# A change to a kernel

A Trainium2 kernel in Tile. Each change is traced through the code before it is run; then its result is given, and at the end why.

## The inputs

From the reference program:

~~~python
D_MODEL = 1024
BATCH = 1
SEQ = 1024
DEPTH = 1
GRID_W = 64
NA_HEAD_DIM = 64
NA_WIDTH = D_MODEL // 2
NA_HEADS = NA_WIDTH // NA_HEAD_DIM
NA_KH = 8
NA_KW = 16
GLA_HEADS = 4
GLA_VAL_WIDTH = D_MODEL - NA_WIDTH
GLA_DV = GLA_VAL_WIDTH // GLA_HEADS
GLA_DK = GLA_DV // 2
GLA_KEY_WIDTH = GLA_HEADS * GLA_DK
GLA_GATE_RANK = 16
GLA_GATE_NORM = 16.0
GLA_CHUNK = 64
D_MIX = NA_WIDTH + GLA_VAL_WIDTH
D_FF = 4 * D_MODEL
IN_SPLITS = [NA_WIDTH, NA_WIDTH, NA_WIDTH,
             GLA_KEY_WIDTH, GLA_KEY_WIDTH, GLA_VAL_WIDTH, GLA_VAL_WIDTH,
             GLA_GATE_RANK, GLA_GATE_RANK]
D_IN = sum(IN_SPLITS)
EPS = 1e-6
kernel_name = "hybrid_natten_gla_encoder_block"
_drawn_inputs = setup_inputs
def setup_inputs(seed: int = 0) -> dict:
    key = jax.random.key(seed)
    ks = jax.random.split(key, 16)
    nrm = lambda k, shape, s: jax.random.normal(k, shape, jnp.float32) * s
    L = DEPTH
    return {
        "x": nrm(ks[0], (BATCH, SEQ, D_MODEL), 1.0),
        "ln_mix_g": 1.0 + nrm(ks[1], (L, D_MODEL), 0.02),
        "w_in": nrm(ks[2], (L, D_MODEL, D_IN), D_MODEL ** -0.5),
        "na_rpb": nrm(ks[3], (L, NA_HEADS, 2 * NA_KH - 1, 2 * NA_KW - 1), 0.02),
        "gla_gate_up_fwd": nrm(ks[4], (L, GLA_GATE_RANK, GLA_KEY_WIDTH), GLA_GATE_RANK ** -0.5),
        "gla_gate_bias_fwd": nrm(ks[5], (L, GLA_KEY_WIDTH), 0.1),
        "gla_gate_up_bwd": nrm(ks[6], (L, GLA_GATE_RANK, GLA_KEY_WIDTH), GLA_GATE_RANK ** -0.5),
        "gla_gate_bias_bwd": nrm(ks[7], (L, GLA_KEY_WIDTH), 0.1),
        "gla_norm_g": 1.0 + nrm(ks[8], (L, GLA_DV), 0.02),
        "w_out": nrm(ks[9], (L, D_MIX, D_MODEL), D_MIX ** -0.5),
        "ln_ff_g": 1.0 + nrm(ks[10], (L, D_MODEL), 0.02),
        "w_ff1": nrm(ks[11], (L, D_MODEL, D_FF), D_MODEL ** -0.5),
        "w_ff2": nrm(ks[12], (L, D_FF, D_MODEL), D_FF ** -0.5),
        "ln_final_g": 1.0 + nrm(ks[13], (D_MODEL,), 0.02),
    }
def setup_inputs(seed=0):
    import zlib
    import numpy as np
    out = dict(_drawn_inputs(seed))
    spreads = {}
    factors = {'ln_mix_g': 2.951,
     'na_rpb': 41.136,
     'gla_gate_bias_fwd': 4.035,
     'gla_gate_bias_bwd': 4.263,
     'gla_norm_g': 6.445,
     'ln_ff_g': 10.278,
     'ln_final_g': 7.498}
    for name, (base, spread) in spreads.items():
        noise = np.random.default_rng([zlib.crc32(name.encode()), seed]).standard_normal(out[name].shape)
        drawn = base * np.exp(spread * noise) if base else spread * noise
        out[name] = __import__('jax').numpy.asarray(drawn.astype(out[name].dtype))
    for name, factor in factors.items():
        out[name] = (out[name] * factor).astype(out[name].dtype)
    return out
~~~

## The kernel

This version passes the check below. Parts that the changes do not touch are left out, as marked.

~~~python
from contextlib import ExitStack
import numpy as np
import concourse.bass as bass
import concourse.tile as tile
from concourse import mybir
from concourse._compat import with_exitstack
from concourse.masks import make_identity
F32 = mybir.dt.float32
F32R = mybir.dt.float32r
U32 = mybir.dt.uint32
AF = mybir.ActivationFunctionType
ALU = mybir.AluOpType
PSUM = bass.MemoryType.PSUM
DRAM = bass.MemoryType.DRAM
P = 128
D = 1024
T = 1024
H = 512
NK = D // P
ROWS, COLS = 16, 64
NB = 8
CW = 8
NH = 8
GH = 4
CH = 64
NCH = T // CH
FF = 4096
FCH = 4
EPS = 1e-6
LNSH = 2.0 ** -44
NEG = -1.0e36
GLA_PRE = 11
# ... lines 33 to 44 stand in the diff
SOON_V = 50
NA_PRE = 8
NA_LATE = 4
NA_NEXT = 1
NA_FILL = (
    ((4, 1, 2), (1, 2, 1), (2, 3, 2), (1, 2, 2), (1, 0, 3), (2, 2, 2), (2, 4, 4), (1, 2, 1)),
    ((2, 2, 2), (2, 1, 3), (3, 3, 1), (2, 1, 3), (2, 1, 1), (2, 2, 2), (2, 2, 2), (1, 2, 2)),
    ((2, 2, 1), (1, 2, 3), (2, 3, 3), (2, 2, 2), (2, 0, 2), (2, 2, 1), (2, 2, 4), (0, 2, 2)),
    ((1, 1, 1), (1, 2, 1), (0, 5, 7), (0, 2, 5), (2, 1, 2), (2, 0, 1), (2, 1, 3), (2, 1, 12)),
)
WARM = 8
@with_exitstack
def block_kernel(ctx, tc, xT, g_mix, w_in, w_z, rpb, na_mask, gu, gb, g_gla, sel_f, sel_b,
                 rst, w_out, g_ff, w1, w2, g_fin, out):
    nc = tc.nc
    V, S, DMA, G = nc.vector, nc.scalar, nc.sync, nc.gpsimd
    L = "left"
    R = "right"
    pool = lambda name, side, bufs=1: tc.tile_pool(name=name, bufs=bufs, side=side)
    ps = ctx.enter_context(tc.tile_pool(name="ps", bufs=2, space=PSUM))
    dr = ctx.enter_context(tc.tile_pool(name="dr", bufs=1, space=DRAM))
    cst = ctx.enter_context(pool("cst", L))
    ctx.enter_context(pool("padl", L)).tile([P, 16], F32, tag="padl", name="padl")
    stg_stack = ExitStack()
    stg = stg_stack.enter_context(pool("stg", L, 2))
    ctx.enter_context(pool("padr", R)).tile([P, 24], F32, tag="padr", name="padr")
    def bank(tag, name):
        return ps.tile([P, H], F32, tag=tag, name=name)
# ... lines 73 to 82 left out
    for t, a in ((gff, g_ff), (gfin, g_fin), (ggla, g_gla), (gbs, gb)):
        G.dma_start(t, a)
# ... lines 85 to 89 left out
    G.tensor_scalar(gbn, gbs, -1.0, None, op0=ALU.mult)
# ... lines 91 to 99 left out
    class Fill:
        def __init__(self):
            self.gens, self.lates = [], []
        def add(self, gen, name=None):
            self.gens.append((gen, name))
        def later(self, steps, do, name):
            self.lates.append([steps, do, name])
        def step(self):
            try:
                next(self.gens[0][0])
            except StopIteration:
                self.gens.pop(0)
                return 0
            for t in self.lates:
                t[0] -= 1
            while self.lates and self.lates[0][0] <= 0:
                self.lates.pop(0)[1]()
            return 1
        def run(self, steps=1 << 30):
            while steps > 0 and self.gens:
                steps -= self.step()
        def at(self, table, *place):
            for i in place:
                table = table[i]
            self.run(table)
        def until(self, name):
            while any(n == name for _, n in self.gens):
                self.step()
            while any(t[2] == name for t in self.lates):
                self.lates.pop(0)[1]()
    def weights(block, eng=None):
# ... lines 131 to 141 stand in the diff
        wl = stg.tile([P, D], F32R, tag="wl", name="wl")
        for i in range(steps):
            c = slice(i * D // steps, (i + 1) * D // steps)
            S.copy(wh[:, c], wf[:, c])
            (eng or V).tensor_tensor(wl[:, c], wf[:, c], wh[:, c].bitcast(F32), op=ALU.subtract)
        return wh, wl
    def product(dst, w, xh, xl, ks=range(NK), woff=0, first=True, last=True):
        wh, wl = w
        for k in ks:
            a = wh[:, woff + k * P: woff + (k + 1) * P]
            b = wl[:, woff + k * P: woff + (k + 1) * P]
            h, l = xh(k), xl(k)
            PE.matmul(dst, a, h, start=first and k == ks[0], stop=False)
            PE.matmul(dst, a, l, start=False, stop=False)
            PE.matmul(dst, b, h, start=False, stop=last and k == ks[-1])
            yield
    def run(gen):
        for _ in gen:
            pass
    def rstd_from(v, scale, wk, tag, n, tmp=None, bufs=1, y=None, split=False):
        if y is None:
            y = wk.tile([P, n], F32, tag=tag + "y", name=tag + "y")
        t = wk.tile([P, n], F32, tag=tmp or tag + "t", name=tag + "t", bufs=bufs)
        S.activation(t, v, AF.Ln, bias=epsb, scale=scale * LNSH)
        S.activation(y, t, AF.Exp, bias=expb, scale=-0.5)
        u = wk.tile([P, n], F32, tag=tmp or tag + "u", name=tag + "u", bufs=bufs)
        if split:
            V.tensor_scalar(u, v, -0.5 * scale, -0.5 * EPS, op0=ALU.mult, op1=ALU.add)
        else:
            S.activation(u, v, AF.Identity, bias=epsn, scale=-0.5 * scale)
        S.activation(t, y, AF.Square)
        V.tensor_tensor(t, t, u, op=ALU.mult)
        V.scalar_tensor_tensor(y, t, 1.5, y, op0=ALU.add, op1=ALU.mult)
        return y
    yg_pool = ctx.enter_context(ExitStack())
    yg_p = yg_pool.enter_context(pool("yg", L))
    yg = [yg_p.tile([P, T], F32, tag=f"yg{h}", name=f"yg{h}") for h in range(GH)]
    n_stack = ExitStack()
    n_p = n_stack.enter_context(pool("nT", R))
    nh = n_p.tile([P, NK, T], F32R, tag="nh", name="nh")
    nl = n_p.tile([P, NK, T], F32R, tag="nl", name="nl")
    rms = n_p.tile([P, T], F32, tag="rms", name="rms")
    def proj_part(d, w, c0, n):
# ... lines 185 to 196 stand in the diff
    guh = g0.tile([P, GH * P], F32R, tag="guh", name="guh")
    gul = g0.tile([P, GH * P], F32R, tag="gul", name="gul")
    rsts = g0.tile([P, H], F32, tag="rsts", name="rsts")
    qd, kd = {}, {}
# ... lines 201 to 207 stand in the diff
                dst = dic[2 * g + i]
                a, b = (slice(0, 64), slice(64, 128))[::1 - 2 * i]
                V.scalar_tensor_tensor(dst[a, c], d[a, :], sc, rms[a, c], op0=ALU.mult, op1=ALU.mult)
                S.copy(dst[b, c], dst[a, c])
        return ev
    Q = 256
    with pool("x", R) as xp:
        xq, wf0 = [], []
        wzf = xp.tile([P, NK, 32], F32, tag="wzf", name="wzf")
        wz = xp.tile([P, NK, P], F32R, tag="wz", name="wz")
        V.memset(wz.bitcast(U32), 0)
        guf = xp.tile([P, GH * P], F32, tag="guf", name="guf")
        def load_x(q):
            xs = xp.tile([P, NK, Q], F32, tag="xs", name="xs", bufs=4)
            for k0, k1 in ((0, 2), (2, 4), (4, 6), (6, 8)) if q == 0 else ((0, 4), (4, 8)):
                DMA.dma_start(xs[:, k0:k1, :], xT[:, k0:k1, q * Q:(q + 1) * Q])
            xq.append(xs)
        def load_w(blk):
            wf = stg.tile([P, D], F32, tag="wf", name="wf")
            for c in (slice(0, D // 2), slice(D // 2, D)):
                DMA.dma_start(wf[:, c], w_in[blk, :, c])
            wf0.append(wf)
        def do_x(q):
            sl = slice(q * Q, (q + 1) * Q)
            xs = xq[q]
            for k in range(NK):
                S.activation(nh[:, k, sl], xs[:, k, :], AF.Copy, scale=gmix[:, k:k + 1])
                V.scalar_tensor_tensor(nl[:, k, sl], xs[:, k, :], gmix[:, k:k + 1],
                                       nh[:, k, sl].bitcast(F32), op0=ALU.mult, op1=ALU.subtract)
        def do_norm(q):
            sl = slice(q * Q, (q + 1) * Q)
            sq = xq[q]
            for k in range(0, NK, 4):
                if q < 2:
                    G.tensor_tensor(sq[:, k:k + 4, :], sq[:, k:k + 4, :], sq[:, k:k + 4, :], op=ALU.mult)
                else:
                    S.activation(sq[:, k:k + 4, :], sq[:, k:k + 4, :], AF.Square)
            V.tensor_tensor(sq[:, 0:4, :], sq[:, 0:4, :], sq[:, 4:8, :], op=ALU.add)
            V.tensor_tensor(sq[:, 0:2, :], sq[:, 0:2, :], sq[:, 2:4, :], op=ALU.add)
            V.tensor_tensor(sq[:, 0, :], sq[:, 0, :], sq[:, 1, :], op=ALU.add)
            v = bank("t", "ssq")
            PE.matmul(v[:, :Q], ones, sq[:, 0, :], start=True, stop=True)
            rstd_from(v[:, :Q], 1.0 / D, xp, "n", Q, y=rms[:, sl])
# ... lines 251 to 265 left out
        def qk_mm(bb, tag, w, q):
# ... lines 267 to 269 left out
            run(proj_part(bb[hf], w, q * Q, Q))
        warm = bank("mm", "warm")
        for _ in range(WARM):
# ... lines 273 to 285 left out
        w_q0 = split(wf0[0], steps=2)
        qk_mm(qb, "s", w_q0, 0)
        w_k0 = split(wf0[1], steps=2)
# ... lines 289 to 309 left out
        G.dma_start(guf, gu)
        G.dma_start(rsts, rst)
# ... lines 312 to 319 left out
    def na_proj(p, nm, parts, tmp):
        def ev(hf, d):
            t = tmp()
            with tc.high_priority(offset=SOON):
                V.tensor_tensor(t, d, rms[:, hf * H:(hf + 1) * H], op=ALU.mult)
            x = [perm(x, hf) for x in parts]
            for i in range(2):
                own, other = slice(i * 64, i * 64 + 64), slice(64 - i * 64, 128 - i * 64)
                ti, hi = nat(t[own, :]), x[i][own]
                S.copy(hi, ti)
                if nm == "k":
                    S.copy(x[i][other], ti)
                lo, eng = (x[2][own], V) if nm == "k" else (x[i][other], G)
                eng.tensor_tensor(lo, ti, hi.bitcast(F32), op=ALU.subtract)
        return proj({"q": 12, "k": 16}[nm] + p, ev)
    yn_p = yg_pool.enter_context(pool("yn", L))
    q0 = [yn_p.tile([P, T], F32R, tag=f"yn{2 + i}", name=f"q0{i}") for i in range(2)]
    rpb1 = dr.tile([CW, NH, 3, 31, CW], F32, tag="rpb1", name="rpb1")
    rpb2 = dr.tile([P, NH, 3, P], F32, tag="rpb2", name="rpb2")
    def bias_cols(cs):
        for c in cs:
            for dl in range(3):
                o = 8 * dl + 7 - c
                DMA.dma_start(rpb1[c, :, dl, :, :], rpb[:, :, o:o + CW])
    def bias_rows(rs):
        for r in rs:
# ... lines 346 to 352 stand in the diff
            vt = gp.tile([P, NCH // 2, P], F32, tag="vtok", name=f"vtok{h}", bufs=2)
            vtok[h] = vt
            def ev(hf, d):
                tmp = gp.tile([P, H], F32, tag="g1", name="vtmp", bufs=2)
                with tc.high_priority(offset=SOON):
                    V.tensor_tensor(tmp, d, rms[:, hf * H:(hf + 1) * H], op=ALU.mult)
                def transposes():
                    tb = bank("t", f"vt{h}_{hf}")
                    for i in range(4):
                        PE.transpose(tb[:, i * P:(i + 1) * P], tmp[:, i * P:(i + 1) * P], ident)
                    S.copy(vt[:, hf * 4:(hf + 1) * 4, :], tb.rearrange("p (a b) -> p a b", a=4))
                fill.later(GLA_LATE, transposes, ("v", h))
            yield from proj(4 + h, ev)
        def gla_r(h):
            def ev(hf, d):
                c = slice(hf * H, (hf + 1) * H)
                t = gp.tile([P, H], F32, tag="g0", name="rt", bufs=2)
                m = gp.tile([P, H], F32, tag="g1", name="rm", bufs=2)
                with tc.high_priority(offset=SOON):
                    V.tensor_tensor(m, d, rms[:, c], op=ALU.mult)
                S.activation(t, m, AF.Abs)
                S.activation(t, t, AF.Exp, scale=-1.0)
# ... lines 375 to 381 left out
                else:
                    gated.add((h, hf))
            return proj(8 + h, ev)
        def make_masks():
            selF = gp.tile([P, 1, P], F32, tag="selF", name="selF")
            selB = gp.tile([P, 1, P], F32, tag="selB", name="selB")
            G.dma_start(selF, sel_f)
            G.dma_start(selB, sel_b)
            asb = [gp.tile([P, 4, P], F32, tag=f"asb{i}", name=f"asb{i}") for i in range(2)]
            for a in asb:
                G.memset(a, 0.0)
            masks.extend([selF, selB, asb])
        def gla_gates(h, between=0):
            b = g0.tile([P, T], F32, tag="b", name=f"b{h}")
            for hf in range(2):
                c = slice(hf * H, (hf + 1) * H)
                go(hf * between)
                d = bank("s", f"la{h}_{hf}")
                PE.matmul(d, guh[:, h * P:(h + 1) * P], zT[:, c], start=True, stop=False)
                PE.matmul(d, gul[:, h * P:(h + 1) * P], zT[:, c], start=False, stop=True)
                t = gp.tile([P, H], F32, tag="g0", name="lt", bufs=2)
                m = gp.tile([P, H], F32, tag="g1", name="lm", bufs=2)
                S.activation(t, d, AF.Abs, bias=gbs[:, h:h + 1])
                S.activation(m, d, AF.Relu, bias=gbn[:, h:h + 1], scale=-1.0)
                S.activation(t, t, AF.Exp, scale=-1.0)
                S.activation(t, t, AF.Ln, bias=1.0)
                V.tensor_tensor(m, m, t, op=ALU.add)
                V.tensor_tensor_scan(b[0:64, c], rsts[0:64, :], m[0:64, :], 0.0,
                                     op0=ALU.mult, op1=ALU.add)
                V.tensor_tensor_scan(b[64:128, c][:, ::-1], rsts[64:128, ::-1], m[64:128, ::-1],
                                     0.0, op0=ALU.mult, op1=ALU.add)
            return b
        def gla_keys(h, b):
            b3 = b.rearrange("p (n c) -> p n c", c=CH)
            kD = g0.tile([P, T], F32, tag="kD", name=f"kD{h}")
            dec = gp.tile([P, NCH], F32, tag="dec", name=f"dec{h}", bufs=2)
            bl = gp.tile([P, NCH], F32, tag="bl", name=f"bl{h}")
            for (lo, hi, e) in ((0, 64, CH - 1), (64, 128, 0)):
                V.tensor_copy(bl[lo:hi, :], b3[lo:hi, :, e])
            S.activation(dec, bl, AF.Exp, scale=-1.0 / 16)
            V.tensor_tensor(kD.rearrange("p (n c) -> p n c", c=CH), b3,
                            bl.unsqueeze(2).to_broadcast([P, NCH, CH]), op=ALU.subtract)
            S.activation(kD, kD, AF.Exp, scale=1.0 / 16)
            V.tensor_tensor(kD, kD, kd[h], op=ALU.mult)
            qD = gp.tile([P, T], F32, tag="qD", name=f"qD{h}", bufs=2)
            kI = gp.tile([P, T], F32, tag="kI", name=f"kI{h}", bufs=2)
            S.activation(kI, b, AF.Exp, scale=1.0 / 16)
            V.tensor_tensor(kI, kI, kd[h], op=ALU.mult)
            S.activation(qD, b, AF.Exp, scale=-1.0 / 16)
            V.tensor_tensor(qD, qD, qd[h], op=ALU.mult)
            return dec, kD, qD, kI
        def gla_ktok(h, kD):
            kt = g0.tile([P, NCH // 2, P], F32, tag="kt", name=f"kt{h}", bufs=2)
            for hf in range(2):
                tb = bank("t", f"kt{h}_{hf}")
# ... lines 437 to 440 left out
            st = gp.tile([P, NCH, P], F32, tag="st", name=f"st{h}")
            G.memset(st[0:64, 0, :], 0.0)
            G.memset(st[64:128, NCH - 1, :], 0.0)
            return kt, st
        def gla_contrib(h, kt, st, hf):
            cb = [bank("s", f"c{h}_{hf}_{i}") for i in range(2)]
            for i in range(8):
                n = hf * 8 + i
                o = 64 * (n % 2)
                PE.matmul(cb[n % 2][:, (i // 2) * P:(i // 2 + 1) * P],
                          kt[o:o + 64, n // 2, :], vtok[h][o:o + 64, n // 2, :],
# ... lines 452 to 459 left out
        def gla_within(h, hf, qD, kI):
            selF, selB, asb = masks
            a = [bank("s", f"a{h}_{hf}_{i}") for i in range(2)]
# ... lines 463 to 471 left out
        def gla_scan(dec, st):
            for i in range(1, NCH - 1):
                V.scalar_tensor_tensor(st[0:64, i + 1, :], st[0:64, i, :], dec[0:64, i:i + 1],
                                       st[0:64, i + 1, :], op0=ALU.mult, op1=ALU.add)
                j = NCH - 1 - i
                V.scalar_tensor_tensor(st[64:128, j - 1, :], st[64:128, j, :], dec[64:128, j:j + 1],
                                       st[64:128, j - 1, :], op0=ALU.mult, op1=ALU.add)
        def gla_intra(h, hf):
            ob = bank("o", f"o{h}_{hf}")
            for i in range(4):
                PE.matmul(ob[:, i * P:(i + 1) * P], vtok[h][:, hf * 4 + i, :], masks[2][hf][:, i, :],
                          start=i == 0, stop=False, skip_group_check=True)
            return ob
        def gla_inter(hf, ob, st, qD):
            for i in range(8):
                n = hf * 8 + i
                PE.matmul(ob[:, i * CH:(i + 1) * CH], st[:, n, :], qD[:, n * CH:(n + 1) * CH],
                          start=False, stop=i == 7, skip_group_check=True)
            sq = gp.tile([P, H], F32, tag="g0", name="osq", bufs=2)
            S.activation(sq, ob, AF.Square)
            return sq
        def gla_norm(h, hf, ob, sq):
            c = slice(hf * H, (hf + 1) * H)
            v = bank("t", f"ov{h}_{hf}")
            PE.matmul(v, ones, sq, start=True, stop=True)
            r = rstd_from(v, 1.0 / P, gp, "n", H, "g1", 2)
            if (h, hf) in gated:
                V.tensor_tensor(r, yg[h][:, c], r, op=ALU.mult)
            V.tensor_tensor(yg[h][:, c], r, ob, op=ALU.mult)
            normed.add((h, hf))
        def gla_qk(g):
            for which, blk in ((0, g), (1, 2 + g)):
# ... lines 504 to 513 stand in the diff
        for h in range(GH):
# ... lines 515 to 520 stand in the diff
            bias_cols(range(2 * h, 2 * h + 2))
            fill.at(GLA_FILL, h, 1)
            fill.until(("v", h))
            gla_contrib(h, kt, st, 0)
            fill.at(GLA_FILL, h, 2)
            gla_contrib(h, kt, st, 1)
            gla_scan(dec, st)
            fill.at(GLA_FILL, h, 3)
            gla_within(h, 0, qD, kI)
            fill.at(GLA_FILL, h, 4)
            gla_within(h, 1, qD, kI)
            fill.at(GLA_FILL, h, 5)
            if h + 1 < GH:
                bs[h + 1] = gla_gates(h + 1)
            ob = [gla_intra(h, 0)]
            fill.at(GLA_FILL, h, 6)
            ob.append(gla_intra(h, 1))
            fill.at(GLA_FILL, h, 7)
            sq = [gla_inter(0, ob[0], st, qD)]
            fill.at(GLA_FILL, h, 8)
            sq.append(gla_inter(1, ob[1], st, qD))
            fill.at(GLA_FILL, h, 9)
# ... lines 543 to 548 stand in the diff
    yn_q = yg_pool.enter_context(pool("yn01", L))
    yn = [yn_q.tile([P, T], F32, tag=f"yn{h}", name=f"yn{h}") for h in range(2)]
    KO = (4, 5, 6, 7, 0, 1, 2, 3)
    yhl, vhl = {}, {}
    yk = lambda k: yn[k] if k < 4 else yg[k - 4]
    half = lambda pl, name: pl.tile([P, NK, 2, H], F32R, tag="half", name=name)
    def to_parts(hf, ks, eng):
        c = slice(hf * H, (hf + 1) * H)
        t = yhl[hf]
        for k in ks:
            i = KO.index(k)
            S.copy(t[:, i, 0, :], yk(k)[:, c])
            (eng if i % 2 else V).tensor_tensor(t[:, i, 1, :], yk(k)[:, c], t[:, i, 0, :].bitcast(F32), op=ALU.subtract)
    def out_mm(o, hf, w, ks):
        t = yhl[hf]
        return product(o, w, lambda k: t[:, KO.index(k), 0, :], lambda k: t[:, KO.index(k), 1, :], ks=ks)
    def sums(hf, d, ks, eng=None, w=None, ahead=()):
        w = w or weights(w_out[d], eng)
        o = bank("mm", f"op{hf}_{d}")
        for i, _ in enumerate(out_mm(o, hf, w, ks)):
            to_parts(hf, ahead[i:i + 1], G)
            yield
        add(hf, d, o)
    def add(hf, d, o):
        c = slice(hf * H, (hf + 1) * H)
        with tc.high_priority(offset=SOON_O):
            V.tensor_tensor(hT[:, d, c], hT[:, d, c], o, op=ALU.add)
    with pool("na", L) as ap, pool("qkv", L) as qp:
        msk = ap.tile([P, 4, P], F32, tag="msk", name="msk")
        G.dma_start(msk, na_mask)
        def bias_for(p):
            bt = ap.tile([P, 2, 7, P], F32, tag="bt", name=f"bt{p}")
            DMA.dma_start(bt[:, :, 0:3, :], rpb2[:, 2 * p:2 * p + 2, :, :])
            rows = msk[:, 3:4, :].to_broadcast([P, 2, P])
            for i in range(2):
                for o, src, m in ((3, 1, rows), (5, 0, rows), (0, 0, msk[:, 0:3, :])):
                    n = 3 if o == 0 else 2
                    V.scalar_tensor_tensor(bt[:, i, o:o + n, :], bt[:, i, src:src + n, :], 8.0, m,
                                           op0=ALU.mult, op1=ALU.add)
            return bt
# ... lines 589 to 595 stand in the diff
                vhl[p] = ap.tile([P, NB, 2, P], F32R, tag="vhl", name=f"vhl{p}")
                for g in range(2):
                    tb = bank("mm" if p + 1 == NH // 2 else "t", f"nvt{p}_{g}")
                    for i in range(4):
                        j = 4 * g + i
                        PE.transpose(tb[:, i * P:(i + 1) * P], vT[0][:, j * P:(j + 1) * P], ident)
                    src = tb.rearrange("p (a h d) -> p a h d", a=4, h=2)
                    hi = vhl[p][:, 4 * g:4 * g + 4, :, 0:64]
                    with tc.high_priority(offset=SOON_V):
                        S.copy(hi, src)
                        V.tensor_tensor(vhl[p][:, 4 * g:4 * g + 4, :, 64:128], src, hi.bitcast(F32),
# ... lines 607 to 613 stand in the diff
                    fill.later(NA_LATE, transposes, ("v", p))
            return proj(20 + p, ev)
        def softmax(p, b, q, k, bt):
            k0, k1 = max(b - 1, 0), min(b + 1, NB - 1)
            n = (k1 - k0 + 1) * P
            boff = 384 if b == 0 else 640 if b == NB - 1 else 0
            sc = [bank("s", f"sc{p}_{b}_{i}") for i in range(2)]
            c, kc = slice(b * P, (b + 1) * P), slice(k0 * P, (k1 + 1) * P)
            for i in range(2):
                PE.matmul(sc[i][:, :n], q[i][:, c], k[i][:, kc], start=True, stop=False)
            for i in range(2):
                o = slice(i * 64, (i + 1) * 64)
                PE.matmul(sc[i][:, :n], q[i][o, c], k[2][o, kc], start=False, stop=True)
            sm = ap.tile([P, 2, 3], F32, tag="sm", name="sm", bufs=4)
            xs = []
            for i in range(2):
                x = ap.tile([P, 384], F32, tag="x", name="xsc", bufs=4)
                V.tensor_tensor_reduce(x[:, :n], sc[i][:, :n], bt.rearrange("p h a b -> p h (a b)")[:, i, boff:boff + n], -0.125, 3.0e38,
                                       op0=ALU.add, op1=ALU.min, accum_out=sm[:, i, 0:1])
                S.activation(x[:, :n], x[:, :n], AF.Exp, scale=-1.0, bias=sm[:, i, 0:1],
# ... lines 634 to 636 left out
                xs.append(x)
            return xs
        def turn(p, b, xs, pt):
            k0, k1 = max(b - 1, 0), min(b + 1, NB - 1)
            nk = k1 - k0 + 1
            for i in range(2):
                tb = bank("t", f"pt{p}_{b}_{i}")
# ... lines 644 to 646 left out
                for j in range(nk):
                    kt = k0 + j
# ... lines 649 to 652 left out
                    else:
                        runs.append([off, off, j, 1])
# ... lines 655 to 660 left out
        def pv(p, kt, pt, ob):
# ... lines 662 to 665 left out
            if kt >= 5:
                todo.append((1, kt, hi, min(kt + 1, NB - 1)))
            for bk, k, a, b in todo:
                for i in range(2):
                    new = (i, bk) not in ob
                    if new:
                        ob[i, bk] = bank("o", f"no{p}_{i}_{bk}")
                    for part in range(2):
                        PE.matmul(ob[i, bk][:, (a % 4) * P:(b % 4 + 1) * P], vhl[p][:, k, i, :],
                                  pt[i][part][:, k % 3, a - k + 1:b - k + 2, :],
                                  start=new and part == 0,
                                  stop=part == 1 and k == min(4 * bk + 4, NB - 1),
                                  skip_group_check=True)
            if kt in (4, NB - 1):
                for i in range(2):
                    evac_o(p, i, bk, ob[i, bk])
        def evac_o(p, i, bk, o):
            tmp = qp.tile([P, H], F32, tag="qt", name="otmp", bufs=2)[0:64, :]
            S.copy(tmp, o[64:128, :])
            dst = yn[p][i * 64:(i + 1) * 64, :].rearrange("p (r b c) -> p b r c", r=ROWS, b=NB)
            pr = lambda t: t.rearrange("p (b r c) -> p b r c", b=4, r=ROWS)
# ... lines 687 to 693 stand in the diff
        xs = softmax(0, 0, *qk, bt)
        for p in range(NH // 2):
            if p > 1:
                yn.append(yn_p.tile([P, T], F32, tag=f"yn{p}", name=f"yn{p}"))
            if p + 1 < NH // 2:
                nxt = qk_tiles(p + 1)
                fill.add(na_proj(p + 1, "q", nxt[0], qt))
                fill.add(na_proj(p + 1, "k", nxt[1], qt), ("k", p + 1))
                fill.add(na_v(p + 1), ("v", p + 1))
            pt = [[ap.tile([P, 3, 3, P], F32R, tag=f"pt{i}{j}", name=f"pt{p}{i}{j}") for j in range(2)]
                  for i in range(2)]
            ob = {}
            for b in range(NB):
                fill.at(NA_FILL, p, b, 0)
                if b + 1 < NB:
                    xn = softmax(p, b + 1, *qk, bt)
                fill.at(NA_FILL, p, b, 1)
                turn(p, b, xs, pt)
                if b + 1 == NB and p + 1 < NH // 2:
                    fill.until(("k", p + 1))
                    qk, bt = nxt, bias_for(p + 1)
                    fill.run(NA_NEXT)
                    xn = softmax(p + 1, 0, *qk, bt)
                xs = xn
                fill.at(NA_FILL, p, b, 2)
                if b == 2:
                    fill.until(("v", p))
                    pv(p, 0, pt, ob)
# ... lines 722 to 727 stand in the diff
                    yhl[0] = half(a1, "y0")
                    DMA.dma_start(hT[:, :, 0:H], xT[:, :, 0:H])
                    to_parts(0, KO[:2], V)
                    for d in range(NK):
                        fill.add(sums(0, d, KO[:-1], G, ahead=KO[2:-1] if d == 0 else ()))
            pv(p, NB - 1, pt, ob)
    a2 = ctx.enter_context(pool("a2", R))
    a3 = yg_pool.enter_context(pool("a3", L))
    yp_stack = ExitStack()
    yp = yp_stack.enter_context(pool("op", R, 2))
    n0, acc = half(a2, "n0"), {}
    def ff_in(hf, d):
        c = slice(hf * H, (hf + 1) * H)
        if d == 0:
            acc[hf] = sq = yp.tile([P, H], F32, tag="acc", name=f"acc{hf}")
        else:
            sq = yp.tile([P, H], F32, tag="sq", name="sq2")
        S.activation(sq, hT[:, d, c], AF.Square)
        if d:
            (V if hf else G).tensor_tensor(acc[hf], acc[hf], sq, op=ALU.add)
# ... lines 748 to 754 left out
    def to_two(h, l, x, eng=None, kept=False):
# ... lines 756 to 758 left out
        (eng or V).tensor_tensor(l, x, h.bitcast(F32), op=ALU.subtract)
    DMA.dma_start(hT[:, :, H:T], xT[:, :, H:T])
    yhl[1] = half(a3, "y1")
    fill.run()
    w10 = weights(w_out[0], G)
    wf = stg.tile([P, D], F32, tag="wf", name="wf")
    kl = KO[-1]
    DMA.dma_start(wf.rearrange("p (d a) -> p d a", d=NK),
                  w_out[:, :, kl * P:(kl + 1) * P].rearrange("d p a -> p d a"))
    wk = split(wf, G)
    to_parts(0, KO[-1:], V)
    to_parts(1, KO, V)
    run(sums(1, 0, KO, w=w10))
    for d in range(NK):
        o = bank(("t", "s", "o")[d % 3], f"opl_{d}")
        t = yhl[0][:, NK - 1]
        run(product(o, wk, lambda k: t[:, 0, :], lambda k: t[:, 1, :], ks=(0,), woff=d * P))
        add(0, d, o)
        ff_in(0, d)
    ff_in(1, 0)
    for d in range(1, NK):
        run(sums(1, d, KO, V if d < 4 else G))
        ff_in(1, d)
        if d == 2:
            r0 = rstd_from(ff_sum(0), 1.0 / D, yp, "rs", H, "sq", 2, y=acc[0])
# ... lines 784 to 787 left out
    yg_pool.close()
    stg_stack.close()
    late = lambda name: tc.tile_pool(name=name, bufs=1, side=L, reuse_waits="tile")
    mp = ctx.enter_context(late("mp"))
    mw = ctx.enter_context(late("mw"))
    mu = ctx.enter_context(late("mu"))
    KW = {1: "A11", 2: "A12", 3: "S4", 4: "A22", 5: "S1", 6: "S2", 7: "S3"}
    KB = {1: "B11", 2: "B21", 3: "B22", 4: "T4", 5: "T1", 6: "T2", 7: "T3"}
    FIRST_SUMS = {"S3": ("A11", "A11", "A21", ALU.subtract), "S2": (None, "A22", "S3", ALU.subtract),
                  "S1": ("A21", "A21", "A22", ALU.add), "S4": ("A12", "A12", "S2", ALU.subtract)}
    SECOND_SUMS = {"S1": (None, "A21", "A22", ALU.add), "S3": ("A21", "A11", "A21", ALU.subtract),
# ... lines 799 to 801 left out
    def low(l, x, h, eng):
        return kp(eng.tensor_tensor(l, x, h.bitcast(F32), op=ALU.subtract))
    class Weights:
        def __init__(self, src, order, table=None):
            self.t, self.table = {}, table
            for q in order:
                self.t[q] = mw.tile([P, D], F32, tag="raw", name=q, bufs=4)
                kp(DMA.dma_start(self.t[q], src[("A11", "A12", "A21", "A22").index(q)]))
        def sum(self, dst, i):
            t, (place, a, b, op) = self.t, self.table[dst]
            if dst not in t:
                t[dst] = t[place] if place else mu.tile([P, D], F32, tag="S", name=dst)
            c = slice(i * H, (i + 1) * H)
            kp(V.tensor_tensor(t[dst][:, c], t[a][:, c], t[b][:, c], op=op))
        def high(self, key, i):
            ph = mp.tile([P, H], F32R, tag="ph", name="ph", bufs=3)
# ... lines 818 to 820 left out
        def low(self, hx):
            pl = mp.tile([P, H], F32R, tag="pl", name="pl", bufs=3)
            low(pl, hx[1], hx[0], V)
            return hx[0], pl
    def ub(name):
        return mu.tile([P, H], F32, tag="ub", name=name, bufs=9)
    def uhigh(x):
        uh = mp.tile([P, H], F32R, tag="uh", name="uh", bufs=3)
        kp(S.copy(uh, x))
        return uh, x
    def ulow(hx, eng):
        ul = mp.tile([P, H], F32R, tag="ul", name="ul", bufs=3)
        return (hx[0], ul), low(ul, hx[1], hx[0], eng)
# ... lines 834 to 845 left out
    class First(Stage):
# ... lines 847 to 852 left out
        def late(self, p, g):
            u = self.u
            for key in {1: ("S2",) if g else ("S3",), 2: ("S1",)}.get(p, ()):
# ... lines 856 to 868 left out
        def mm(self, p, g):
            w, bk = self.parts.pop((p, g)), (p in (1, 6, 7, 4), g)
            new = p in (1, 2, 5)
            if new:
                self.b[bk] = bank("mm" if p == 1 else "s", f"u{p}_{g}")
            o = self.b[bk]
            t, k0 = npt[KB[p]]
            for k in range(4):
                for n, (a, x) in enumerate(((w[0], 0), (w[0], 1), (w[1], 0))):
                    PE.matmul(o, a[:, k * P:(k + 1) * P], t[:, k0 + k, x, :], start=new and k == n == 0,
                              stop=k == 3 and n == 2, skip_group_check=True)
        def sums(self, p, g):
            if p in (2, 3, 7):
                t = self.u[{2: "B11", 7: "B22", 3: "B12"}[p], g]
                kp(V.tensor_tensor(t, t, self.b[p == 7, g], op=ALU.add))
# ... lines 884 to 895 left out
    class Second(Stage):
# ... lines 897 to 902 left out
        def tsum(self, key, i):
            a, b = {"T2": ("B22", "T1"), "T3": ("T2", "B11"), "T4": ("B21", "T2")}[key]
            u, pl = self.u, self.place
            kp(V.tensor_tensor(u[pl[key], i], u[pl.get(a, a), i], u[pl.get(b, b), i], op=ALU.subtract))
        def early(self, p, i):
            for key, n in {(1, 0): (("S2", 0),), (1, 1): (("S4", 0),), (5, 0): (("T2", 0),),
                           (5, 1): (("T2", 1),), (6, 0): (("S4", 1),), (6, 1): (("T3", 0),),
                           (3, 0): (("T3", 1),), (2, 0): (("T4", 0),), (2, 1): (("T4", 1),)}.get((p, i), ()):
# ... lines 911 to 914 left out
        def prep2(self, p, i):
            x = self.u[self.place.get(KB[p], KB[p]), i]
# ... lines 917 to 925 left out
        def lows(self, p, i, gate=None):
            self.pu[p, i], op = ulow(self.hu[p, i], G)
            if gate is not None:
                tc.add_manual_dep(op.ins, gate.ins.name,
                                  mybir.DependencyInfo(mybir.DependencyClass.Sync, mybir.DependencyReason.DATA),
                                  reason="beside sums from PSUM")
        def mm(self, p, i, lows=(), s=slice(0, H), done=True):
            (wh, wl), (uh, ul) = self.pw[p, i], self.pu[p, i]
            for j in range(4):
                k = (p in (1, 6, 7, 4), j)
                new = p in (1, 2, 5) and i == 0
                if new:
                    self.b[k] = bank(("o", "t")[j // 2] if p == 1 else ("mm", "s")[j // 2], f"f{p}_{j}")
                o = self.b[k]
                for n, (a, x) in enumerate(((wh, uh), (wl, uh), (wh, ul))):
                    m = PE.matmul(o[:, s], a[:, j * P:(j + 1) * P], x[:, s], start=new and n == 0,
                                  stop=i == 1 and n == 2, skip_group_check=True)
                if i:
                    self.add(p, j, o, s)
# ... lines 945 to 947 left out
        def add(self, p, j, o, s):
            for d, c0 in {1: ((j, 0),), 5: ((j + 4, H),), 6: ((j, H),), 3: ((j, H),),
                          7: ((j + 4, H),), 2: ((j, 0),), 4: ((j + 4, 0),)}[p]:
                c = slice(c0 + s.start, c0 + s.stop)
                kp(V.tensor_tensor(hT[:, d, c], hT[:, d, c], o[:, s], op=ALU.add))
    class FirstPlain(Stage):
# ... lines 954 to 958 left out
        def mm(self, p, kh):
            (hf, m), w = p, self.parts.pop((p, kh))
            if kh == 0:
                self.o = bank("s" if hf else "mm", f"u{hf}_{m}")
            t, k0 = npt[f"B{kh + 1}{hf + 1}"]
            for k in range(4):
                for n, (a, x) in enumerate(((w[0], 0), (w[0], 1), (w[1], 0))):
                    PE.matmul(self.o, a[:, k * P:(k + 1) * P], t[:, k0 + k, x, :],
# ... lines 967 to 974 left out
    class SecondPlain(Stage):
# ... lines 976 to 978 left out
        def prep2(self, p, hf):
# ... lines 980 to 982 left out
            uu, _ = ulow(uhigh(self.u[f"B{k // 2 + 1}{hf + 1}", k % 2]), V)
            self.parts[p, hf] = self.wp + uu
        def mm(self, p, hf):
            wh, wl, uh, ul = self.parts.pop((p, hf))
            mh, k = p
            for j in range(4):
                if k == 0:
                    self.b[hf, j] = bank((("o", "t"), ("mm", "s"))[hf][j // 2], f"f{mh}_{hf}_{j}")
                o = self.b[hf, j]
                for n, (a, x) in enumerate(((wh, uh), (wl, uh), (wh, ul))):
                    PE.matmul(o, a[:, j * P:(j + 1) * P], x, start=k == n == 0, stop=k == 3 and n == 2,
                              skip_group_check=True)
                if k == 3:
                    c, d = slice(hf * H, (hf + 1) * H), mh * 4 + j
                    kp(V.tensor_tensor(hT[:, d, c], hT[:, d, c], o, op=ALU.add))
    halves, jobs, at = [], {}, [0]
    def stage(st):
        halves.extend((st, p, i) for p, i in st.order)
    def job(k, do, *args):
        jobs.setdefault(k, []).append((do, args))
    def prepare(k):
        get = lambda n: halves[n] if 0 <= n < len(halves) else None
        st, p, i = halves[k]
        if get(k - 1):
            halves[k - 1][0].sums(*halves[k - 1][1:])
        st.early(p, i)
        for n, what in ((k + 1, "prep1"), (k + 2, "prep2")):
            if get(n):
                getattr(halves[n][0], what)(*halves[n][1:])
        st.late(p, i)
        if get(k - 1):
            halves[k - 1][0].acts(*halves[k - 1][1:])
        for do, args in jobs.get(k, ()):
            do(*args)
    def go_on(n):
        for _ in range(n):
# ... lines 1019 to 1033 left out
    with tc.high_priority(offset=150):
        for n in range(2):
            p, i = f1.order[n]
            ph = mp.tile([P, H], F32R, tag="ph", name="ph", bufs=3)
            pl = mp.tile([P, H], F32R, tag="pl", name="pl", bufs=3)
# ... lines 1039 to 1043 left out
    rstd_from(v1, 1.0 / D, mp, "rs", H, "uh", 3, y=r1)
    go_on(1)
    yp_stack.close()
    n3 = ctx.enter_context(late("n3"))
# ... lines 1048 to 1052 left out
    def place(key, k):
        t, k0 = npt[key]
        return t[:, k0 + k, 0, :], t[:, k0 + k, 1, :]
    def whole(dst, key, k):
        h, l = place(key, k)
        kp(G.tensor_tensor(dst, h.bitcast(F32), l.bitcast(F32), op=ALU.add))
# ... lines 1059 to 1063 left out
    def normed(key, k):
        c = {"B12": 0, "B22": 1}[key]
        if k == 0 and "S" not in b:
            b["S"] = mu.tile([P, D], F32, tag="S", name="b0")
        b[key, k] = t = (b["S"][:, c * H:(c + 1) * H] if k == 0 else
                         mp.tile([P, H], F32, tag=("uh", "ul")[c], name=f"b{c}{k}", bufs=3))
        kp(V.scalar_tensor_tensor(t, hT[:, 4 * c + k, H:T], gff[:, 4 * c + k:4 * c + k + 1], r1,
                                  op0=ALU.mult, op1=ALU.mult))
        put(key, k, t)
    def sums123(k, step):
# ... lines 1074 to 1079 left out
        else:
            kp(V.tensor_tensor(b12, b12, b["B11", k], op=ALU.subtract))
            kp(V.tensor_tensor(b22, b22, b["B11", k], op=ALU.add))
            put("T1", k, b12)
            put("T2", k, b22)
    def sum4(k, step):
        if step == 0:
            b["x", k] = x = [mp.tile([P, H], F32, tag=tag, name=f"b4{k}", bufs=3) for tag in ("uh", "ul")]
# ... lines 1088 to 1107 left out
        f1.after = f2 = Second(c, f1.u)
# ... lines 1109 to 1122 left out
    k0 = len(halves)
    for n, do, q in ((8, wpart, 0), (9, wpart, 1), (10, wpart, 2), (11, wpart, 3), (12, upart, 4), (12, upart, 5),
                     (13, upart, 6)):
        job(k0 - 14 + n, do, q)
# ... lines 1127 to 1129 left out
    def aside(n):
        for _ in range(min(n, len(beside))):
            do, args = beside.pop(0)
            do(*args)
    def finish(c0, n, acc, sq, last):
# ... lines 1135 to 1138 left out
        r = rstd_from(v[:, :n], 1.0 / D, mp, "f", n, "uh", 3, split=True, y=ub("fy")[:, :n])
        yield
        for k0 in range(0, NK, 2):
            for k in (k0, k0 + 1):
                (V if last or k < 2 else G).tensor_tensor(hT[:, k, c], hT[:, k, c], r, op=ALU.mult)
            kp(DMA.dma_start(out[:, k0:k0 + 2, c], hT[:, k0:k0 + 2, c]))
            yield
    aside(2)
    before = iter(())
    for c0, n in ((H, H), (0, Q), (Q, Q)):
# ... lines 1149 to 1151 left out
        for d in range(NK):
            o = bank("o" if d % 2 else "t", f"f7_{d}_{c0}")[:, :n]
# ... lines 1154 to 1158 left out
            kp(V.tensor_tensor(hT[:, d, c], hT[:, d, c], o, op=ALU.add))
            if d > 1:
                kp(V.tensor_tensor(acc, acc, sq, op=ALU.add))
# ... lines 1162 to 1166 left out
            kp(S.activation(hT[:, d, c], hT[:, d, c], AF.Copy, scale=gfin[:, d:d + 1]))
            if d > 0:
                next(before, None)
        before = finish(c0, n, acc, sq, c0 == Q)
    for _ in before:
        pass
def _layout(x, ln_mix_g, w_in, na_rpb, gla_gate_up_fwd, gla_gate_bias_fwd, gla_gate_up_bwd,
            gla_gate_bias_bwd, gla_norm_g, w_out, ln_ff_g, w_ff1, w_ff2, ln_final_g):
    f = np.float32
    col = lambda g: np.ascontiguousarray(np.asarray(g).reshape(NK, P).T)
    def blocks(w):
        n = w.shape[1] // P
        return np.ascontiguousarray(
            w.reshape(NK, P, n, P).transpose(2, 1, 0, 3).reshape(n, P, D))
    w = np.asarray(w_in)[0]
# ... lines 1182 to 1189 left out
    gb = np.concatenate([np.asarray(gla_gate_bias_fwd)[0].reshape(GH, 64).T,
                         np.asarray(gla_gate_bias_bwd)[0].reshape(GH, 64).T], axis=0)
# ... lines 1192 to 1201 left out
    same = (tok[:, None] // CH) == (tok[None] // CH)
# ... lines 1203 to 1207 left out
    return dict(
        xT=np.ascontiguousarray(np.asarray(x)[0].T.reshape(NK, P, T).transpose(1, 0, 2)),
        g_mix=col(ln_mix_g),
        w_in=blocks(w[:, order]),
# ... lines 1212 to 1220 left out
        w1=np.ascontiguousarray(w1q.reshape(nchunk, 4, P, D)),
        w2=np.ascontiguousarray(w2q.reshape(nchunk, 4, P, D)),
        g_fin=col(ln_final_g),
    )
_ORDER = ["xT", "g_mix", "w_in", "w_z", "rpb", "na_mask", "gu", "gb", "g_gla", "sel_f", "sel_b",
          "rst", "w_out", "g_ff", "w1", "w2", "g_fin"]
def kernel(**inputs):
    import concourse.bacc as _bacc
    from concourse.bass_utils import run_bass_kernel_spmd as _run
# ... lines 1230 to 1232 left out
    for name in _ORDER:
        a = host[name]
        arrays[f"in_{name}"] = a
        args.append(nc.dram_tensor(f"in_{name}", a.shape, mybir.dt.from_np(a.dtype),
                                   kind="ExternalInput").ap())
    args.append(nc.dram_tensor("out_0", (P, NK, T), F32, kind="ExternalOutput").ap())
# ... lines 1239 to 1242 left out
    return np.ascontiguousarray(got.transpose(2, 1, 0).reshape(1, T, D))
~~~

## The check

Each version is built for the chip and then run in the instruction-level simulator with its race detector on. The run must end, and the outputs must be finite and agree with the reference within bounds. A version can fail by a data race, a semaphore race, a deadlock, NaN or inf, wrong values, a read of memory that it has not written, or a refusal by the build. The simulator fills memory that was never written with NaN and refuses most reads of bytes that still belong to an earlier tile. Tile gives a tile its slot at its first write; tiles of one tag take their slots in the order in which the code first writes them, while other ready work may be reordered; a deadlock over slots is found when the kernel is built.

## Change 1, to the kernel above

~~~diff
--- before.py
+++ after.py
@@ -33,12 +33,12 @@
 GLA_MID = 7
 GLA_LATE = 8
 GLA_FILL = (
-    (17, 4, 3, 3, 5, 3, 2, 3, 6, 0, 3),
-    (8, 2, 5, 2, 4, 2, 3, 3, 5, 0, 4),
-    (10, 4, 3, 4, 4, 3, 4, 3, 6, 0, 2),
-    (13, 3, 3, 4, 3, 2, 3, 3, 3, 0, 7),
+    (18, 4, 3, 3, 5, 5, 2, 3, 6, 0, 3),
+    (8, 2, 5, 3, 4, 2, 3, 3, 5, 0, 4),
+    (10, 4, 3, 4, 4, 4, 4, 3, 6, 0, 2),
+    (13, 4, 3, 9, 3, 2, 3, 3, 3, 0, 7),
 )
-FILL_ORDER = (('v', 0), ('r', 0), ('v', 1), ('q', 1), ('r', 1), ('v', 2), ('v', 3), ('r', 3), ('r', 2), ('n', 0))
+FILL_ORDER = (('v', 0), ('r', 0), ('v', 1), ('q', 1), ('r', 1), ('v', 2), ('v', 3), ('r', 3), ('r', 2), ('n', 0), ('k', 0))
 SOON = 200
 SOON_W = 100
 SOON_O = 100
@@ -131,11 +131,13 @@
         with tc.high_priority(offset=SOON_W):
             wf = stg.tile([P, D], F32, tag="wf", name="wf")
             DMA.dma_start(wf, block)
+            if eng is not None:
+                return split(wf, eng)
+            wl = stg.tile([P, D], F32R, tag="wl", name="wl")
+            S.activation(wl, wf, AF.Copy, scale=-1.0)
+            G.dma_start(wl, block, accum_op=ALU.add)
             wh = stg.tile([P, D], F32R, tag="wh", name="wh")
-            wl = stg.tile([P, D], F32R, tag="wl", name="wl")
             S.copy(wh, wf)
-            S.activation(wl, wh.bitcast(F32), AF.Copy, scale=-1.0)
-            G.dma_start(wl, block, accum_op=ALU.add)
             return wh, wl
     def split(wf, eng=None, steps=1):
         wh = stg.tile([P, D], F32R, tag="wh", name="wh")
@@ -185,12 +187,14 @@
         c = slice(c0, c0 + n)
         return product(d[:, c0 % H:c0 % H + n], w, lambda k: nh[:, k, c], lambda k: nl[:, k, c])
     def proj(blk, evac):
-        w = weights(w_in[blk], G)
+        w = weights(w_in[blk], G if blk == 4 else None)
         for hf in range(2):
             d = bank("mm", f"proj{blk}_{hf}")
             yield from proj_part(d, w, hf * H, H)
             evac(hf, d)
     fill = Fill()
+    k_stack = ExitStack()
+    gk = k_stack.enter_context(pool("glak", R))
     gla_stack = ExitStack()
     g0 = gla_stack.enter_context(pool("gla0", R))
     zT = g0.tile([P, T], F32R, tag="zT", name="zT")
@@ -201,7 +205,7 @@
     def qk_evac(g, which):
         dic, sc, t = ((qd, 0.125, "q"), (kd, 1.0, "k"))[which]
         for i in range(2):
-            dic[2 * g + i] = g0.tile([P, T], F32, tag=f"{t}d{i}", name=f"{t}d{2*g+i}")
+            dic[2 * g + i] = (g0 if t == "q" and i else gk).tile([P, T], F32, tag={"k0": "k00", "q0": "k10", "k1": "k20"}.get(f"{t}{i}", "qd1"), name=f"{t}d{2*g+i}")
         def ev(hf, d):
             c = slice(hf * H, (hf + 1) * H)
             for i in range(2):
@@ -346,7 +350,7 @@
             DMA.dma_start(rpb2[r * CW:(r + 1) * CW].rearrange("c h d a -> c (h d) a"),
                           rpb1[:, :, :, 15 - r:31 - r, :].rearrange("c h d a b -> c (h d) (a b)"))
     with pool("gla", R) as gp:
-        vtok, keep = {}, {}
+        vtok, k0 = {}, []
         gated, normed = set(), set()
         masks = []
         def gla_v(h):
@@ -504,10 +508,14 @@
                 yield from proj(blk, qk_evac(g, which))
         def first_q(_):
             return na_proj(0, "q", q0, lambda: gp.tile([P, H], F32, tag="g1", name="qt", bufs=2))
+        def first_k(_):
+            print("first_k starts")
+            k0.extend(gk.tile([P, T], F32R, tag=f"k{i}0", name=f"k{i}0p0") for i in range(3))
+            yield from na_proj(0, "k", k0, lambda: gp.tile([P, H], F32, tag="g1", name="qt", bufs=2))
         def go(n):
             fill.run(n)
         for kind, i in FILL_ORDER:
-            gen = {"v": gla_v, "r": gla_r, "q": gla_qk, "n": first_q}[kind](i)
+            gen = {"v": gla_v, "r": gla_r, "q": gla_qk, "n": first_q, "k": first_k}[kind](i)
             fill.add(gen, (kind, i))
         go(GLA_PRE)
         bs = {0: gla_gates(0, GLA_MID)}
@@ -515,6 +523,7 @@
             if not masks:
                 make_masks()
             fill.until(("q", h // 2))
+            print("keys", h, [n for _,n in fill.gens][:2])
             dec, kD, qD, kI = gla_keys(h, bs[h])
             fill.at(GLA_FILL, h, 0)
             kt, st = gla_ktok(h, kD)
@@ -543,6 +552,7 @@
             gla_norm(h, 0, ob[0], sq[0])
             fill.at(GLA_FILL, h, 10)
             gla_norm(h, 1, ob[1], sq[1])
+            print("end", h, [n for _,n in fill.gens][:2])
         bias_rows(range(ROWS))
         fill.run()
     gla_stack.close()
@@ -589,7 +599,7 @@
         def qk_tiles(p):
             f = lambda pl, tag: pl.tile([P, T], F32R, tag=tag, name=f"{tag}p{p}")
             q = q0 if p == 0 else [f(yn_p, "yn3"), f(qp, "qc")] if p == 2 else [f(qp, "qa"), f(qp, "qb")]
-            return q, [f(qp, f"k{i}{p % 2}") for i in range(3)]
+            return q, k0 if p == 0 else [f(qp if p % 2 else gk, f"k{i}{p % 2}") for i in range(3)]
         def na_v(p):
             vT = []
             def transposes():
@@ -607,7 +617,7 @@
                                         op=ALU.subtract)
             def ev(hf, d):
                 if not hf:
-                    vT.append(qp.tile([P, T], F32, tag=f"k2{1 - p % 2}", name=f"vT{p}"))
+                    vT.append((gk if p % 2 else qp).tile([P, T], F32, tag=f"k2{1 - p % 2}", name=f"vT{p}"))
                 with tc.high_priority(offset=SOON):
                     V.tensor_tensor(perm(vT[0], hf), nat(d), nat(rms[:, hf * H:(hf + 1) * H]), op=ALU.mult)
                 if hf:
@@ -687,7 +697,6 @@
             V.tensor_tensor(dst[:, 4 * bk:4 * bk + 4], pr(o[0:64, :]), pr(tmp), op=ALU.add)
         qt = lambda: qp.tile([P, H], F32, tag="qt", name="qt", bufs=2)
         qk = qk_tiles(0)
-        run(na_proj(0, "k", qk[1], qt))
         fill.add(na_v(0), ("v", 0))
         bt = bias_for(0)
         fill.run(NA_PRE)
@@ -722,6 +731,7 @@
                 if b > 1:
                     pv(p, b - 1, pt, ob)
                 if b == 2 and p + 1 == NH // 2:
+                    k_stack.close()
                     n_stack.close()
                     hT = ctx.enter_context(pool("h", R)).tile([P, NK, T], F32, tag="hT", name="hT")
                     a1 = ctx.enter_context(pool("a1", R))
~~~

### Trace

1. The hunks in order.
- `GLA_FILL`: head 0 rises by 3 steps, heads 1 and 2 by 1, head 3 by 7; `FILL_ORDER` gains `('k', 0)` at the end.
- `weights`: with `eng` given it returns `split(wf, eng)`; without, `wl` is written from `wf` with scale -1, then gets an accumulating DMA of `block`; `wh` comes last. Tags `wf`, `wh`, `wl` in `stg` (2 slots).
- `proj`: `eng` is `G` only for block 4, else `None`.
- New right-side pool `glak` (`gk`, 1 slot per tag), opened before `gla0`.
- `qk_evac`: `kd` i=0 goes to tag `k00`, `qd` i=0 to `k10`, `kd` i=1 to `k20`, all in `gk`; `qd` i=1 stays `qd1` in `g0`.
- `keep` is replaced by the list `k0`.
- `first_k`: three F32R tiles `k00`, `k10`, `k20` in `gk`, filled by `na_proj(0, "k", ...)`; temp tag `g1`, banks `mm`.
- Two prints.
- `qk_tiles`: p=0 uses `k0`; even p uses `gk`, odd p `qp`.
- `vT`: odd p goes to `gk` tag `k20`.
- The direct `na_proj(0, "k", ...)` run is removed.
- `k_stack.close()` before `n_stack.close()`.

2. The old `weights` ignored `eng` and always formed the low part thus: `S.copy(wh, wf)` rounds into F32R, `S.activation(wl, wh.bitcast(F32), AF.Copy, scale=-1.0)` stores -hi, and the DMA adds `block`, leaving w - hi. `product` forms `wh·h + wh·l + wl·h`, so `wl` must hold the residue of w.

3. The new path without `eng` reads `S.activation(wl, wf, AF.Copy, scale=-1.0)`, with `wl` an F32R tile. What lands in `wl`? The kernel relies throughout on a ScalarE copy into F32R rounding, as in `do_x`, where `nl` is `xs*g - nh`. Here the write is round(-w). The old write was round(-round(w)) = -round(w). The two agree if rounding is symmetric in sign, which holds for round-to-nearest-even and for truncation of the mantissa; the Trainium skill does not say which rounding the F32R write uses. If the write did not round at all, `wh` would equal w and `wl` would be 0 after the add. In both cases `wl` ends as w - `wh`, so the values match.

4. Ordering on that path: the DMA `G.dma_start(wl, block, accum_op=ALU.add)` reads and writes `wl` after the activation on the same tile, a dependency Tile tracks by tile access. It is issued from GpSimd, which the Trainium skill's "DMA: Bandwidth & Descriptors" names as the only issuer for accumulate and cast; the same page warns about other writes beside an accumulate, and the only other writer of `wl` is the activation before it. `S.copy(wh, wf)` follows on ScalarE and touches another tile. Slot order: `wl` is now first written before `wh`; both wait for readers two weights back, which are matmuls earlier in program order. No cycle forms.

5. The path with `eng`: `split(wf, eng)` is the function already used for `w_q0` and `wk`. With `G`, `tensor_tensor(wl, wf, wh.bitcast(F32))` has only SBUF operands, legal for GpSimd. `sums(0, d, KO[:-1], G)`, `weights(w_out[0], G)` and `sums(1, d, KO, V or G)` now take it. In the tail `w10` takes one `wh`/`wl` slot, `wk` the second; `sums(1, 1, ...)` reuses the slot of `w10` after `run(sums(1, 0, ...))`, and `sums(1, 2, ...)` that of `wk` after the `opl` loop. Two slots suffice.

6. Tag sequences in `gk`, one slot each. `k00`: kd0, kd2, k00p0, k00p2. `k10`: qd0, qd2, k10p0, k10p2. `k20`: kd1, kd3, k20p0, vT1, k20p2, vT3. All are [128, 1024] 4-byte tiles, 4 KiB per partition. The last readers of `qd[h]` and `kd[h]` are in `gla_keys(h)`. So kd3 must be first written after `gla_keys(1)` in program order, and k20p0 after `gla_keys(3)`, or a slot wait would close a cycle.

7. Step count. Each `proj` yields 16 times; `gla_qk(1)` yields 32. Queue positions: v0 1–16, r0 17–32, v1 33–48, q1 49–80, r1 81–96, v2 97–112, v3 113–128, r3 129–144, r2 145–160, n0 161–176, k0 177–192. Before the loop: `GLA_PRE` 11 plus `go(1*7)` = 18. Head 0 sums 18+4+3+3+5+5+2+3+6+0+3 = 52, reaching 70. At `until(("v",0))` the count is 40, so nothing is forced.

8. In q1, block 1 (q) covers 49–64: `qk_evac` runs at step 49, after `gla_keys(0)`; qd2 follows qd0, already read. qd3 follows qd1 on `qd1`; its first write comes at step 57, before `gla_keys(1)` in program order. Is that a deadlock? The old tag `f"{t}d{i}"` shared slots the same way, but that alone closes nothing; the count must be checked. The old head 0 summed to 49, so the first q evac (step 57) fell in head 1, after `gla_keys(1)`: 67 would be the old count with 18 before, which is also past 57. The count therefore disagrees with the passing code.

9. Resolving it. The `go` calls inside `gla_r`/`gla_v` do not exist; the offset lies in whether the first projections yield as assumed. With old total 18+49 = 67 before `gla_keys(1)`, the write of qd3 at step 57 would precede the read of qd1. Rechecking `gla_gates`: `go(hf * between)` gives 7, `GLA_PRE` 11. Rechecking head 0 old: 17+4+3+3+5+3+2+3+6+0+3 = 49. Rechecking `gla_v`, `gla_r`: one `proj` each, 2×8 yields. `product` yields once per k, NK = 8. The count stands unless `Fill.step` is misread: the step that meets `StopIteration` counts 0. So the passing code wrote qd3 before `gla_keys(1)` in issue order; Tile reorders ready work, so the write waits for the release while `gla_keys(1)` runs, provided `gla_keys(1)` does not need anything held by the stalled evac. That stalled evac holds an `mm` bank (2 slots); `gla_keys(1)` needs `bs[1]`, from `s` banks, and no `mm` bank. The wait resolves.

10. The new boundary: kd3's first write is at step 73, after 70, so after `gla_keys(1)`; kd2 only follows kd0. Head 1 sums to 39, reaching 109; head 2 to 43, reaching 152. `gla_keys(3)` is issued at 152. Head 3 sums to 50, covering all to 192. `first_k` starts at 177 and first writes at 185, long after the reads of kd2, qd2, kd3. Those three slots are free.

11. `first_k` is a generator, so `k0` is filled at step 177; `fill.run()` precedes `qk_tiles(0)`. `na_proj` writes both halves of `x[0]`, `x[1]` and both of `x[2]` over i = 0, 1 and hf = 0, 1. `softmax(0, 0, ...)` reads complete tiles.

12. NA phase: vT1 on `k20` follows k20p0, read by `softmax(0, b)` up to b = 7; the old tag `k20` in `qp` had the same sequence, and only the pool moved. vT3 is consumed by `until(("v", 3))` at b == 2 before `k_stack.close()`; p=3 keys live in `qp`. Right-side order is nT, glak, with `gla0` and `gla` closed: closing glak before nT is last-in first-out. Space: GLA phase unchanged (12 KiB moved from `g0`), NA phase moves 12 KiB left to right.

13. Weighing. No certain fault was found. The riskiest access is `wl` written from `wf` in place of `wh`, closed by sign-symmetric rounding on the F32R write and the DMA add. Residual risks are a slot deadlock from the shifted fill counts and the layout of the later pools. The forecast is a pass.

Verdict before the run: it passes the check (chance of passing: 66 in 100).

### Result

The version deadlocked.

~~~text
DeadlockException: Deadlock detected!
Tile st3_2010 (needed by I-2011, InstMemset from kernel.py::446) is waiting for a slot of tag 'st' of pool 'gla' (bufs=1); all of that tag's slots are held by st2_1586.
Tile nu_1479 (needed by I-1480, InstActivation from kernel.py::173) is waiting for a slot of tag 'g1' of pool 'gla' (bufs=2); all of that tag's slots are held by nt_1476, vtmp_1457.
Tile vt2_0_1535 (needed by I-1536, InstMatmult from kernel.py::98) is waiting for a slot of tag 't' of pool 'ps' (bufs=2); all of that tag's slots are held by ov1_0_1473, ov1_1_1498.
Tile wl_1837 (needed by I-1838, InstActivation from kernel.py::137) is waiting for a slot of tag 'wl' (without tag= or offset=, a tile's tag is its name) of pool 'stg' (bufs=2); all of that tag's slots are held by wl_1546, wl_1697.
Tile wh_1840 (needed by I-1841, InstTensorCopy from kernel.py::140) is waiting for a slot of tag 'wh' (without tag= or offset=, a tile's tag is its name) of pool 'stg' (bufs=2); all of that tag's slots are held by wh_1549, wh_1700.
Tile wf_2121 (needed by I-2122, InstDMACopy from kernel.py::133) is waiting for a slot of tag 'wf' (without tag= or offset=, a tile's tag is its name) of pool 'stg' (bufs=2); all of that tag's slots are held by wf_1835, wf_1971.
If the tiles on a line above must be live at the same time, raise bufs= for their tag or give some of them another tag.
  line 1249, in kernel: with tile.TileContext(nc) as tc:
~~~

## Trying a fix

The message closes on head 1. `nu_1479`, the second `g1` tile of `gla_norm(1, 0)`, waits behind `nt_1476` and `vtmp_1457`. `vtmp` needs its transposes into `vt2_0_1535`, which waits for a `t` bank behind `ov1_0` and `ov1_1`; `ov1_0` is read through `nu`. The `st`, `wl`, `wh` and `wf` lines follow from this. Before head 1 the fill count is 18 + 52 = 70; entries 0 to 8 of the changed row add 35, reaching 105. v2 covers 97 to 112, so its first `evac` falls on 105, with transposes after 112. The old rows gave 101. Those rows set it off: row 0 added three steps, row 1 one. `gla_norm(1, 0)` must precede step 105; moving one step past it keeps every total.

~~~diff
--- before.py
+++ after.py
@@ -35,5 +35,5 @@
 GLA_FILL = (
     (18, 4, 3, 3, 5, 5, 2, 3, 6, 0, 3),
-    (8, 2, 5, 3, 4, 2, 3, 3, 5, 0, 4),
+    (8, 2, 5, 3, 4, 2, 3, 3, 4, 0, 5),
     (10, 4, 3, 4, 4, 4, 4, 3, 6, 0, 2),
     (13, 4, 3, 9, 3, 2, 3, 3, 3, 0, 7),
~~~

`gla_norm(1, 0)` now comes at 104 and `vtmp` is written between the two norms, as in the passing version. `vt2_0` can take the bank of `ov1_0`, whose `nu` no longer waits for `vtmp`. Head 1 still ends at 109, and v3 is transposed by 136, before the norms at 151 and 153. Pool space or a further wait in the moved key tiles could still be hidden behind this deadlock, but the recount finds none, so a pass is likelier. Chance of passing: 77 in 100.

The patched version passed the check.

The run confirms that moving one fill step from before to after `gla_norm(1, 0)` removes this deadlock, and that the pool sizes and moved key tiles pass; the patched version was not run on a chip. It cures the fault, giving up one step of fill before that norm, but it leaves no step to spare: at 104 the norm stands at the last count before `vtmp` is written, and one more step before it brings the fault back. "`gla_norm(1, 0)` must precede step 105" is too strong: the cycle also needs `gla_norm(1, 1)` to take the other `t` bank before the transposes. A first norm at a count of exactly 112 would escape too, since step 112 has issued the transposes and the second half's `vtmp` is written only on the way to step 113. So would a second norm placed after step 112.

## Why change 1 failed

The rule comes from the slot order: a slot frees only after its tile's last reader, and a tag's tiles are first written in code order. A call that needs both slots of a tag cannot finish while a tile with a deferred reader holds one, if that reader can get no bank until the call finishes. Here `ov1_0` held one `t` bank, and `ov1_1`, whose own readers stood behind the same `g1` slots, held the other.

Before the change only the second norm met the pending tile, and the first norm's bank served the transposes. That protection lay in the counts alone.

On a chip. The build stops while the instructions are being ordered, so no program exists and nothing reaches a chip.

The trace in hindsight. Steps 7 and 10 had the numbers ("v2 97–112", "Head 1 sums to 39, reaching 109"), but the trace tested the counts against the `gk` tags, `qd1` and, in step 9, the `mm` banks. No step checked the slots of `g1` or `t`; step 1 only names `g1` as the temp tag of `first_k`. Step 13 left "a slot deadlock from the shifted fill counts" as a residual risk. Subtracting head 1's last entry, 4, from 109 gives the step of v2's first `ev`. The printed `rstd_from(v, 1.0 / P, gp, "n", H, "g1", 2)` shows that both slots are needed at once.

Step 1 miscounts: head 3 rises by 6 steps (44 to 50), not 7. Step 8 is false where it puts the old first q evac (step 57) after `gla_keys(1)`, which came at 67; step 9 corrects this. Step 10 miscounts: head 2 sums to 44, reaching 153, not "43, reaching 152"; its conclusion survives. Step 6's rule that an early first write "would close a cycle" is too strong, as step 9 shows. The passing patched version bears out step 12 on the order and space of the pools.

To carry over. When step counts that interleave deferred work are changed, place every tile with a deferred reader against the fixed calls, on unchanged tags too. Check whether a call, or several calls together, that need all slots of that tag and hold all the banks the deferred reader could take fall between the write and the read.
